# A change to a kernel

A Trainium2 kernel in raw Bass for eight cores. Each change is traced through the code before it is run; then its result is given, and at the end why.

## The inputs

From the reference program:

~~~python
D_MODEL = 1024
BATCH = 4
SEQ = 4096
DEPTH = 1
DEC_BATCH = 16
DEC_SEQ = 32
PAST_LEN = 1024
CHUNK = 64
N_HEADS = 16
N_KV_HEADS = 2
HEAD_DIM = 64
Q_PER_KV = N_HEADS // N_KV_HEADS
WINDOW = 128
WINDOW_CHUNKS = WINDOW // CHUNK
D_POOL = D_MODEL // 2
N_POOL_GROUPS = 4
POOL_GROUP = D_POOL // N_POOL_GROUPS
POOL_WINDOWS = (2, 4, 8, 16)
POOL_HIST = max(POOL_WINDOWS) - 1
D_Q = N_HEADS * HEAD_DIM
D_KV = N_KV_HEADS * HEAD_DIM
D_IN = D_POOL + D_Q + 2 * D_KV + 2 * D_MODEL
SPLITS = (D_POOL, D_POOL + D_Q, D_POOL + D_Q + D_KV, D_POOL + D_Q + 2 * D_KV, D_POOL + D_Q + 2 * D_KV + D_MODEL)
D_FF = 2816
EPS = 1e-6
kernel_name = "streaming_pool_swa_hybrid_step"
def setup_inputs(seed: int = 0) -> dict:
    key = jax.random.key(seed)
    ks = jax.random.split(key, 32)
    nrm = lambda i, shape, s: jax.random.normal(ks[i], shape, jnp.float32) * s
    gain = lambda i, shape: 1.0 + 0.05 * jax.random.normal(ks[i], shape, jnp.float32)
    L = DEPTH
    return {
        "x_prompt": nrm(0, (BATCH, SEQ, D_MODEL), 1.0),
        "x_sample": nrm(1, (DEC_BATCH, DEC_SEQ, D_MODEL), 1.0),
        "state_pool": nrm(2, (L, DEC_BATCH, POOL_HIST, D_POOL), 1.0),
        "cache_k": nrm(3, (L, DEC_BATCH, WINDOW, N_KV_HEADS, HEAD_DIM), 1.0),
        "cache_v": nrm(4, (L, DEC_BATCH, WINDOW, N_KV_HEADS, HEAD_DIM), 1.0),
        "norm_ffn1": gain(5, (L, D_MODEL)),
        "ffn1_w_in": nrm(6, (L, D_MODEL, 2 * D_FF), D_MODEL ** -0.5),
        "ffn1_w_out": nrm(7, (L, D_FF, D_MODEL), D_FF ** -0.5),
        "norm_mix": gain(8, (L, D_MODEL)),
        "w_in": nrm(9, (L, D_MODEL, D_IN), D_MODEL ** -0.5),
        "b_gate": nrm(10, (L, 2, D_MODEL), 0.1),
        "pool_w": nrm(11, (L, N_POOL_GROUPS, POOL_GROUP, POOL_GROUP), POOL_GROUP ** -0.5),
        "pool_b": nrm(12, (L, N_POOL_GROUPS, POOL_GROUP), 0.02),
        "pool_scale": gain(13, (L, D_POOL)),
        "q_norm": gain(14, (L, HEAD_DIM)),
        "k_norm": gain(15, (L, HEAD_DIM)),
        "sinks": nrm(16, (L, N_HEADS), 0.5),
        "w_pool_proj": nrm(17, (L, D_POOL, D_MODEL), D_POOL ** -0.5),
        "w_attn_proj": nrm(18, (L, D_Q, D_MODEL), D_Q ** -0.5),
        "w_out": nrm(19, (L, D_MODEL, D_MODEL), D_MODEL ** -0.5),
        "norm_ffn2": gain(20, (L, D_MODEL)),
        "ffn2_w_in": nrm(21, (L, D_MODEL, 2 * D_FF), D_MODEL ** -0.5),
        "ffn2_w_out": nrm(22, (L, D_FF, D_MODEL), D_FF ** -0.5),
    }
~~~

## The kernel

This version passes the check below. Parts that the changes do not touch are left out, as marked.

~~~python
import numpy as np
import concourse.bass as bass
import concourse.mybir as mybir
from concourse.bass_utils import run_bass_kernel_spmd
F32 = mybir.dt.float32
BF16 = mybir.dt.bfloat16
AF = mybir.ActivationFunctionType
ALU = mybir.AluOpType
D = 1024
KC = 8
DFF = 2816
NJ = 22
DIN = 3840
EPS = 1e-6
NG = 5
GW = 448
TOK = NG * GW
HALO = 128
MAIN = 2048
TM = TOK - HALO
NCH = TOK // 64
NSLOT = 7
BM = 22
BA = 29
BB = 37
BO = 45
BF2 = 49
NA = 71
QUARTERS = [list(range(0, 5)), list(range(5, 10)), list(range(10, 16)), list(range(16, 22))]
HEAD = {1: 5, 2: 2}
NCOL = 160
C_GQ, C_GK, C_BGA, C_BGB, C_PSC, C_PB, C_SINK, C_MASK, C_ZERO, C_EPS, C_INV, C_G1, C_G2, C_G3 = \
    0, 1, 2, 10, 18, 22, 26, 38, 39, 40, 44, 108, 116, 124
C0 = [GW * g for g in range(NG)]
MC0 = [HALO] + C0[1:]
MN = [GW - HALO] + [GW] * (NG - 1)
LOC = [HALO] + [0] * (NG - 1)
class Signal:
    def __init__(self, nc, name, counted, step=1):
        self.sem = nc.alloc_semaphore(name)
        self.name, self.step, self.count = name, step, 0
        self.now = {}
        self.values = counted.get(name)
        counted[name] = self.now
    def __call__(self, *event):
        assert event not in self.now, (self.name, event)
        self.count += self.step
        self.now[event] = self.count
        return self.sem, self.step
    def value(self, event):
        if self.values is None:
            return 1
        if not event:
            return max(self.values.values())
        return self.values[event]
class Engine:
    def __init__(self, engine):
        self.engine = engine
        self.met = {}
    def wait_ge(self, signal, *event):
        v = signal.value(event)
        if self.met.get(signal.name, 0) < v:
            self.engine.wait_ge(signal.sem, v)
            self.met[signal.name] = v
def ffn_steps(f):
    for qi, js in enumerate(QUARTERS):
        head = js[:HEAD[f]] if qi == 0 else []
        for g in range(NG):
            for j in head:
                yield "gu", qi, j, g
        for j in js[len(head):]:
            for g in range(NG):
                yield "gu", qi, j, g
        for g in range(NG):
            for m in range(KC):
                yield "op", qi, g, m
def mixer_steps():
    for g in range(NG):
        if g < NG - 1:
            seq = ["k", "v0", "u3", "q0", "v1", "q1", "u2", "q2y3", "q3", "u1", "q4y2", "q5", "u0", "q6y1", "q7y0"]
        else:
            seq = ["k", "v0", "u3", "v1", "q0", "u2", "q1y3", "u1", "q2y2", "u0", "q3y1", "q4y0", "q5", "q6", "q7"]
        for s in seq:
            y = (g - 1, int(s[3])) if len(s) > 2 and g else None
            yield s[0], g, int(s[1:2] or 0), y
UNITS = [("m", pc) for pc in range(2, NCH - 1)] + [("s", s) for s in range(2)]
NU = len(UNITS)
def program(counted):
    nc = bass.Bass("TRN2", target_bir_lowering=False)
    def din(name, shape):
        return nc.dram_tensor(name, list(shape), F32, kind="ExternalInput").ap()
    def dout(name, shape):
        return nc.dram_tensor(name, list(shape), F32, kind="ExternalOutput").ap()
# ... lines 94 to 114 left out
    xsp = nc.dram_tensor("xsp", [128, NG, KC, GW], F32, kind="Internal").ap()
    base = ((nc.sbuf_base + 63) // 64) * 64
    def at(name, shape, dt, off):
        esz = 4 if dt == F32 else 2
        n = esz
        for s in shape[1:]:
            n *= s
        assert off % 4 == 0 and off + n <= nc.sbuf_top, (name, off, n, nc.sbuf_top)
        return nc.alloc_sbuf_tensor_at(name, list(shape), dt, offset=off), off + ((n + 31) // 32) * 32
    def many(name, count, shape, dt, off):
        out = []
        for i in range(count):
            t, off = at("%s%d" % (name, i), shape, dt, off)
            out.append(t)
        return out, off
# ... lines 130 to 136 left out
    cv_, cur = at("colv", [128, NCOL], F32, cur)
    esk, cur = at("esk", [128, 12], F32, cur)
    bsc, cur = at("bsc", [128, 4], F32, cur)
    hbg, cur = at("hbg", [128, 16], F32, cur)
    dn, cur = at("dn", [128, 8], F32, cur)
    scr = cur
    NSQ = 4
# ... lines 144 to 146 left out
    m0 = cur
    sqa, e = at("sqa", [128, GW], F32, scr + NSQ * GW * 2)
    sqb, e = at("sqb", [128, GW], BF16, e)
    assert e <= scr + (NSQ + 3) * GW * 2
    PT, e = many("PT", 2, [128, 3, 512], BF16, scr)
    yt, e = at("yt", [128, 4, 128], BF16, e)
    tg, e = at("tg", [128, GW], F32, e)
    assert e <= m0
    tb, e = many("tb", 2, [128, GW], F32, scr)
    pb_, e = many("pb", 2, [128, GW], F32, e)
    assert e <= m0
    Abuf, e = at("Abuf", [128, 6, TOK], BF16, m0)
    Wo, e = many("Wo", 2, [128, 6, D], BF16, e)
    sqx, e = many("sqx", 8, [128, GW], BF16, e)
    qT, e = at("qT", [128, 8, TM], BF16, m0)
    mt_off = e
    x4 = x_off + 4 * KC * GW * 4
    mT = [None]
    for g in range(1, NG):
        t, e = at("mT%d" % g, [128, KC, GW], BF16, e)
        mT.append(t)
    ub, e = many("ub", 2, [128, 4, 16 + GW], F32, mt_off)
    SS, e = many("S", 4, [128, 16 + GW], F32, e)
    ktm, e = many("ktm", 2, [128, GW], BF16, e)
    vtm, e = many("vtm", 2, [128, 4, 128], BF16, e)
    kT, e = at("kT", [128, 2, NCH, 2, 64], BF16, x_off)
    Vb, e = at("Vb", [128, NCH, 2, 2, 65], BF16, e)
    ya, e = at("ya", [128, 4, TM], BF16, e)
    kfp, e = at("kfp", [128, 128], F32, e)
    kfs, e = at("kfs", [128, 64], F32, e)
    vfp, e = at("vfp", [128, 128], F32, e)
    vfs, e = at("vfs", [64, 128], F32, e)
    assert e <= x4
    ksT, e = at("ksT", [128, 2, 2, 2, 2, 64], BF16, x4)
    Vs, e = at("Vs", [128, 2, 2, 2, 2, 65], BF16, e)
    Vn, e = at("Vn", [64, 2, 2, 2, 65], BF16, e)
    kns, e = at("kns", [128, 2, 2, 2, 32], BF16, e)
    usT, e = at("usT", [128, 4, 96], F32, e)
    Su, e = many("Su", 2, [128, 96], F32, e)
    mT[0], e = at("mT0", [128, KC, GW - HALO], BF16, e)
    assert e <= ring_off
    ps = nc.alloc_psum_tensor("ps", [128, 8, 512], F32)
    psb = ps.bitcast(BF16)
    def signal(name, step=1):
        return Signal(nc, name, counted, step)
    GU = signal("gate_up")
    OP = signal("out_proj")
    ST = signal("norm_stat")
    PJ = signal("projection")
    QS = signal("qk_stat")
    YM = signal("pool_map")
    SC = signal("scores")
    PV = signal("attended")
    TR = signal("turned")
    GA = signal("gate_a")
    PA = signal("proj_a")
    GB = signal("gate_b")
    PB = signal("proj_b")
    MO = signal("mixer_out")
    ES = signal("sink_exp")
    SI = signal("silu")
    SQ = signal("square")
    LN = signal("norm_ln")
    RS = signal("norm_rstd")
    QQ = signal("qk_square")
    QL = signal("qk_ln")
    QR = signal("qk_rstd")
    EX = signal("exps")
    TG = signal("tanh_a")
    TB = signal("tanh_b")
    CO = signal("consts")
    MU = signal("gated")
    RE = signal("residual")
    HN = signal("normed")
    KN = signal("k_normed")
    VC = signal("v_copied")
    UC = signal("u_copied")
    YS = signal("pooled")
    YD = signal("pool_mapped")
    QN = signal("q_normed")
    DA = signal("denominator")
    DR = signal("reciprocal")
    YT = signal("weighted")
    QC = signal("q_replaced")
    MT = signal("mixed_a")
    PD = signal("gated_b")
    MA = signal("mixed")
    XO = signal("mixer_residual")
    KZ = signal("kv_cleared")
    KO = signal("kv_ones")
    SZ = signal("sample_cleared")
    SO = signal("sample_ones")
    UH = signal("u_halo")
    UA = signal("u_added")
    UD = signal("u_window")
    US = signal("u_sample")
    SA = signal("sample_added")
    SD = signal("sample_window")
    SS3 = signal("squares_summed")
    KP = signal("sample_keys")
    COL = signal("colv_in", 16)
    XIN = [[signal("x_in%d%d" % (g, hf), 16) for hf in range(2)] for g in range(NG)]
    RING = [signal("ring%d" % i, 16) for i in range(NSLOT)]
    WO = [signal("wo%d" % i, 16) for i in range(2)]
    IDN = signal("ident_in", 16)
    PWI = signal("pw_in", 16)
    XSP = [signal("x_spill%d" % g, 16) for g in range(NG)]
    XRE = [signal("x_back%d" % g, 16) for g in range(NG)]
    KSP = [signal("k_spread%d" % g, 16) for g in range(NG)]
    VSP = [signal("v_spread%d" % g, 16) for g in range(NG)]
    VNI = signal("v_new", 16)
    USI = signal("u_state", 16)
    CKI = signal("cache_in", 16)
    OUT = signal("outputs", 16)
    def slot(i):
        return ring[:, 2048 * (i % NSLOT):2048 * (i % NSLOT) + 2048]
    def wblk(i, na=8):
        return slot(i).rearrange("p (a b) -> p a b", a=na)
# ... lines 265 to 269 left out
        for kind, qi, a, b in ffn_steps(f):
# ... lines 271 to 279 left out
    for kind, g, i, y in list(mixer_steps()) + [("", NG, 0, (NG - 1, c)) for c in (3, 2, 1, 0)]:
# ... lines 281 to 295 left out
    def qk_done(s):
        return (KN, s[1]) if s[0] == "k" else (QN, s[1], s[2])
    def pe_program():
# ... lines 299 to 358 left out
        def qk_stat(s):
            n = GW if s[0] == "k" else MN[s[1]]
            x = qk_at[s]
            pe.wait_ge(QQ, *s)
            if x >= 2:
                pe.wait_ge(QL, *qk_steps[x - 2])
            else:
                pe.wait_ge(LN, 2, NG - 1)
            T.matmul(ps[:, 6 + x % 2, 0:n], lhsT=cb[:, 1, :], rhs=sqt[x % NSQ][:, 0:n], start=True,
                     stop=True).then_inc(*QS(*s))
        def pool_map(g, c):
            n = MN[g]
            bk = mix_bank["y", g, c]
            pe.wait_ge(PWI, "pw")
            pe.wait_ge(YS, g, c)
            if g == NG - 1:
                pe.wait_ge(YS, "sample", c, 1)
            if mix_empties["y", g, c]:
                pe.wait_ge(*mix_empties["y", g, c])
            T.matmul(ps[:, bk, 0:n], lhsT=Wpw[:, c, :], rhs=ya[:, c, MC0[g] - HALO:MC0[g] - HALO + n], start=True,
                     stop=True).then_inc(*YM(g, c))
        pe.wait_ge(RE, 1, 3, NG - 1, KC - 1)
        for x, (kind, g, i, y) in enumerate(mixer_steps()):
            if y:
                pool_map(*y)
            pe.wait_ge(HN, 2, g, KC - 1)
            bk = mix_bank[kind, g, i]
            if (kind, i) != ("v", 1) and mix_empties[kind, g, i]:
# ... lines 387 to 394 left out
            elif kind == "v":
                for t in (2 * i, 2 * i + 1):
                    t0 = C0[g] + 128 * t
                    M = 128 if t < 3 else 64
# ... lines 399 to 408 left out
            if x == 0:
                for kc in (6, 7):
                    stat(2, NG - 1, kc)
            if x and main_steps[x - 1] in qk_at:
                qk_stat(main_steps[x - 1])
        qk_stat(main_steps[-1])
        for c in (3, 2, 1, 0):
            pool_map(NG - 1, c)
        def scores(u):
            kind, x = UNITS[u]
            if u:
                pe.wait_ge(EX, u - 1)
            else:
                pe.wait_ge(QN, NG - 1, 7)
                pe.wait_ge(YD, NG - 1, 0)
                pe.wait_ge(QL, "q", NG - 1, 7)
            if kind == "m":
                pe.wait_ge(KSP[x // 7])
                for i in range(3):
                    for h in range(2):
                        mm = T.matmul(ps[:, i, 256 * h:256 * h + 256],
                                      lhsT=kT[:, h, x - 2 + i, :, :].rearrange("p a b -> p (a b)"),
                                      rhs=qT[:, 4 * h:4 * h + 4, 64 * x - HALO:64 * x - HALO + 64], start=True, stop=True)
                mm.then_inc(*SC(u))
            else:
                tm = TM - 64 + 32 * x
                pe.wait_ge(CKI)
                pe.wait_ge(KP)
                for i in range(2):
                    for h in range(2):
                        T.matmul(ps[:, 0, 256 * i + 128 * h:256 * i + 128 * h + 128],
                                 lhsT=ksT[:, x, h, i, :, :].rearrange("p a b -> p (a b)"),
                                 rhs=qT[:, 4 * h:4 * h + 4, tm:tm + 32], start=True, stop=True)
                for h in range(2):
                    mm = T.matmul(ps[0:64, 1, 128 * h:128 * h + 128], lhsT=kns[:, x, h, :, :].rearrange("p a b -> p (a b)"),
                                  rhs=qT[:, 4 * h:4 * h + 4, tm:tm + 32], start=True, stop=True)
                mm.then_inc(*SC(u))
        def attend(u):
            kind, x = UNITS[u]
            pt = PT[u % 2]
            pe.wait_ge(EX, u)
            if kind == "m":
                pe.wait_ge(VSP[(x - 2) // 7])
                pe.wait_ge(VSP[x // 7])
            else:
                pe.wait_ge(VNI)
            pe.wait_ge(KO)
            pe.wait_ge(SO)
            for h in range(2):
                if u:
                    pe.wait_ge(YT, u - 1, h)
                for b2 in range(2 if kind == "m" else 1):
                    o = ps[:, 3 + h, 130 * b2:130 * b2 + 130]
                    if kind == "m":
                        for i in range(3):
                            mm = T.matmul(o, lhsT=pt[:, i, 256 * h + 128 * b2:256 * h + 128 * b2 + 128],
                                          rhs=Vb[:, x - 2 + i, h, :, :].rearrange("k p e -> k (p e)"),
                                          start=(i == 0), stop=(i == 2))
                    else:
                        for i in range(2):
                            T.matmul(o, lhsT=pt[:, 0, 256 * i + 128 * h:256 * i + 128 * h + 128],
                                     rhs=Vs[:, x, i, h, :, :].rearrange("k p e -> k (p e)"), start=(i == 0), stop=False)
                        mm = T.matmul(o, lhsT=pt[0:64, 1, 128 * h:128 * h + 128],
                                      rhs=Vn[:, x, h, :, :].rearrange("k p e -> k (p e)"), start=False, stop=True)
                mm.then_inc(*PV(u, h))
        def turn(u):
            nb_ = 4 if UNITS[u][0] == "m" else 2
            pe.wait_ge(IDN, "ident")
            pe.wait_ge(YT, u, 1)
            if u:
                pe.wait_ge(QC, u - 1)
            for b in range(nb_):
                mm = T.transpose(out=psb[:, 5, 128 * b:128 * b + 128], in_=yt[:, b, :], identity=cb[:, 2, :])
            mm.then_inc(*TR(u))
        for it in range(40):
            c, g = it // NG, it % NG
            w = wblk(BA + c, 16)
            n = MN[g]
            if it < NU:
                scores(it)
            pe.wait_ge(RING[(BA + c) % NSLOT], "w", BA + c)
            if it:
                pe.wait_ge(TG, it - 1)
            for kc in range(KC):
                mm = T.matmul(ps[:, 6, 0:n], lhsT=w[:, kc, :], rhs=hT[:, kc, MC0[g]:MC0[g] + n], start=(kc == 0),
                              stop=(kc == KC - 1))
            mm.then_inc(*GA(it))
            if 0 <= it - 2 < NU:
                turn(it - 2)
            if 0 <= it - 1 < NU:
                attend(it - 1)
            if it:
                pe.wait_ge(MT, it - 1)
            pe.wait_ge(YD, g, 0)
            for x in range(4):
                mm = T.matmul(ps[:, 7, 0:n], lhsT=w[:, 8 + x, :], rhs=ya[:, x, MC0[g] - HALO:MC0[g] - HALO + n],
                              start=(x == 0), stop=(x == 3))
            mm.then_inc(*PA(it))
        for k in range(40):
            c, g = k // NG, k % NG
            w = wblk(BB + c, 16)
            n = MN[g]
            bg = 2 * (k % 4)
            pe.wait_ge(RING[(BB + c) % NSLOT], "w", BB + c)
            if k >= 4:
                pe.wait_ge(TB, k - 4)
            else:
                pe.wait_ge(MT, 39)
                pe.wait_ge(QC, NU - 1)
            for kc in range(KC):
                mm = T.matmul(ps[:, bg, 0:n], lhsT=w[:, kc, :], rhs=hT[:, kc, MC0[g]:MC0[g] + n], start=(kc == 0),
                              stop=(kc == KC - 1))
            mm.then_inc(*GB(k))
            if k >= 4:
                pe.wait_ge(PD, k - 4)
            for x in range(8):
                mm = T.matmul(ps[:, bg + 1, 0:n], lhsT=w[:, 8 + x, :], rhs=qT[:, x, MC0[g] - HALO:MC0[g] - HALO + n],
                              start=(x == 0), stop=(x == 7))
            mm.then_inc(*PB(k))
        for x in range(8 * NG):
            g, m = x // 8, x % 8
            n = MN[g]
# ... lines 531 to 546 left out
    def act_program():
        S, act = nc.scalar, Engine(nc.scalar)
# ... lines 549 to 602 left out
        act.wait_ge(COL, "colv")
        S.activation(out=esk[:], in_=cv_[:, C_SINK:C_SINK + 12], func=AF.Exp).then_inc(*ES("sinks"))
        for kc in range(KC):
            square(1, 0, kc)
# ... lines 607 to 609 left out
        def qk_rstd(s):
            x = qk_at[s]
            n = GW if s[0] == "k" else MN[s[1]]
            t = rst[x % 2]
            act.wait_ge(QS, *s)
            if x >= 2:
                act.wait_ge(*qk_done(qk_steps[x - 2]))
            else:
                act.wait_ge(HN, 2, NG - 1, KC - 1)
            S.activation(out=t[:, 0:n], in_=ps[:, 6 + x % 2, 0:n], func=AF.Ln,
                         bias=cv_[:, C_EPS:C_EPS + 1]).then_inc(*QL(*s))
            act.wait_ge(QL, *s)
            S.activation(out=t[:, 0:n], in_=t[:, 0:n], func=AF.Exp, scale=-0.5).then_inc(*QR(*s))
        for x, s in enumerate(main_steps):
            if s in qk_at:
# ... lines 625 to 629 left out
                else:
                    act.wait_ge(ST, 2, NG - 1, KC - 1)
                S.activation(out=sqt[i % NSQ][:, 0:n], in_=ps[:, mix_bank[s], 0:n], func=AF.Square).then_inc(*QQ(*s))
            if x and main_steps[x - 1] in qk_at:
                qk_rstd(main_steps[x - 1])
        qk_rstd(main_steps[-1])
        act.wait_ge(QN, NG - 1, 7)
        for it in range(40):
            if it < NU:
                kind, x = UNITS[it]
                pt = PT[it % 2]
                act.wait_ge(SC, it)
                if it >= 2:
                    act.wait_ge(PV, it - 2, 1)
                if kind == "m":
                    nh = max(0, 4 - x)
                    for a, z, col in ((0, nh, C_MASK), (nh, 3, C_ZERO)):
                        if z > a:
                            ex = S.activation(out=pt[:, a:z, :], in_=ps[:, a:z, :], func=AF.Exp, scale=0.125,
                                              bias=cv_[:, col:col + 1])
                    ex.then_inc(*EX(it))
                else:
                    S.activation(out=pt[:, 0, :], in_=ps[:, 0, :], func=AF.Exp, scale=0.125, bias=cv_[:, C_ZERO:C_ZERO + 1])
                    S.activation(out=pt[0:64, 1, 0:256], in_=ps[0:64, 1, 0:256], func=AF.Exp, scale=0.125,
                                 bias=cv_[0:64, C_ZERO:C_ZERO + 1]).then_inc(*EX(it))
            c, g = it // NG, it % NG
            n = MN[g]
            act.wait_ge(GA, it)
            act.wait_ge(CO, "gate bias")
            if it:
                act.wait_ge(MT, it - 1)
            S.activation(out=tg[:, 0:n], in_=ps[:, 6, 0:n], func=AF.Tanh, scale=0.5, bias=hbg[:, c:c + 1]).then_inc(*TG(it))
        act.wait_ge(MT, 39)
        for k in range(40):
            c, g = k // NG, k % NG
            n = MN[g]
            act.wait_ge(GB, k)
            if k >= 2:
                act.wait_ge(PD, k - 2)
            S.activation(out=tb[k % 2][:, 0:n], in_=ps[:, 2 * (k % 4), 0:n], func=AF.Tanh, scale=0.5,
                         bias=hbg[:, 8 + c:9 + c]).then_inc(*TB(k))
        for x in range(8 * NG):
            square(3, x // 8, x % 8)
# ... lines 673 to 677 left out
    def dve_program():
        V, dve = nc.vector, Engine(nc.vector)
# ... lines 680 to 684 left out
        dve.wait_ge(COL, "colv")
        V.tensor_tensor(out=bsc[:], in0=cv_[:, C_PB:C_PB + 4], in1=cv_[:, C_PSC:C_PSC + 4], op=ALU.mult).then_inc(*CO("pool bias"))
        V.tensor_scalar(out=hbg[:], in0=cv_[:, C_BGA:C_BGA + 16], scalar1=0.5, scalar2=None, op0=ALU.mult).then_inc(*CO("gate bias"))
        def normed(k, g, kc):
            lo, n, gcol = (LOC[g], MN[g], C_G3) if k == 3 else (0, GW, C_G1 if k == 1 else C_G2)
            dve.wait_ge(RS, k, g)
            if k == 1:
                dve.wait_ge(XIN[g][kc // 4], "x")
            V.scalar_tensor_tensor(
                out=hT[:, kc, C0[g] + lo:C0[g] + lo + n], in0=X[g][:, kc, lo:lo + n],
                scalar=cv_[:, gcol + kc:gcol + kc + 1], in1=rst[norm_at[k, g] % 2][:, 0:n], op0=ALU.mult,
                op1=ALU.mult).then_inc(*HN(k, g, kc))
# ... lines 697 to 733 left out
        def qk_normed(s):
            kind, g, i = s
            bk = mix_bank[s]
            rd = rst[qk_at[s] % 2]
            dve.wait_ge(QR, *s)
            if kind == "q":
                V.scalar_tensor_tensor(out=qT[:, i, MC0[g] - HALO:MC0[g] - HALO + MN[g]], in0=ps[:, bk, 0:MN[g]],
                                       scalar=cv_[:, C_GQ:C_GQ + 1], in1=rd[:, 0:MN[g]], op0=ALU.mult,
                                       op1=ALU.mult).then_inc(*QN(g, i))
                return
            if g >= 2:
                dve.wait_ge(KSP[g - 2])
            kn = V.scalar_tensor_tensor(out=ktm[g % 2][:], in0=ps[:, bk, 0:GW], scalar=cv_[:, C_GK:C_GK + 1],
                                        in1=rd[:, 0:GW], op0=ALU.mult, op1=ALU.mult)
            if g == NG - 1:
                dve.wait_ge(XSP[3], "x")
                V.scalar_tensor_tensor(out=kfp[:], in0=ps[:, bk, 256:384], scalar=cv_[:, C_GK:C_GK + 1],
                                       in1=rd[:, 256:384], op0=ALU.mult, op1=ALU.mult)
                kn = V.scalar_tensor_tensor(out=kfs[:], in0=ps[:, bk, 384:448], scalar=cv_[:, C_GK:C_GK + 1],
                                            in1=rd[:, 384:448], op0=ALU.mult, op1=ALU.mult)
            kn.then_inc(*KN(g))
        def pooled(g, c):
            b = ub[g % 2]
            nm = MN[g] if g < NG - 1 else GW - 64
            lo = MC0[g] - HALO
            dve.wait_ge(UD, g, c)
            dve.wait_ge(XSP[2], "x")
            dve.wait_ge(XSP[3], "x")
            dve.wait_ge(HN, 2, 3, KC - 1)
            V.scalar_tensor_tensor(out=ya[:, c, lo:lo + nm], in0=window(g, c)[:, 16:16 + nm], scalar=1.0 / 2 ** (c + 1),
                                   in1=b[:, c, 16:16 + nm], op0=ALU.mult, op1=ALU.subtract).then_inc(*YS(g, c))
        def pool_mapped(g, c):
            n, lo = MN[g], MC0[g] - HALO
            dve.wait_ge(YM, g, c)
            V.tensor_scalar(out=ya[:, c, lo:lo + n], in0=ps[:, mix_bank["y", g, c], 0:n],
                            scalar1=cv_[:, C_PSC + c:C_PSC + c + 1], scalar2=bsc[:, c:c + 1], op0=ALU.mult,
                            op1=ALU.add).then_inc(*YD(g, c))
        due = {}
        for x, (kind, g, i, y) in enumerate(mixer_steps()):
# ... lines 773 to 778 left out
            if (kind, i) == ("v", 1):
# ... lines 780 to 782 left out
                if g >= 2:
                    dve.wait_ge(VSP[g - 2])
                V.tensor_copy(out=vt[:, 0:3, :], in_=ps[:, bk, 0:384].rearrange("p (i d) -> p i d", i=3))
                vc = V.tensor_copy(out=vt[0:64, 3, :], in_=ps[0:64, bk, 384:512])
# ... lines 787 to 790 left out
            if kind == "u":
# ... lines 792 to 795 left out
                if g >= 2:
                    dve.wait_ge(YS, g - 2, i)
                    dve.wait_ge(UH, g - 1, i)
                V.tensor_copy(out=ub[g % 2][:, i, d0:d0 + n], in_=ps[:, mix_bank["u", g, i], 0:n]).then_inc(*UC(g, i))
                due[x + 4] = (g, i)
            if x in due:
                pooled(*due.pop(x))
            if x >= 2 and main_steps[x - 2] in qk_at:
                qk_normed(main_steps[x - 2])
        for s in main_steps[-2:]:
            qk_normed(s)
        assert not due
        for c in range(4):
            lo = MC0[NG - 1] - HALO + GW - 64
            dve.wait_ge(SD, c)
            for s in range(2):
                V.scalar_tensor_tensor(out=ya[:, c, lo + 32 * s:lo + 32 * s + 32],
                                       in0=Su[0 if c in (0, 2) else 1][:, 48 * s + 16:48 * s + 48], scalar=1.0 / 2 ** (c + 1),
                                       in1=usT[:, c, 48 * s + 16:48 * s + 48], op0=ALU.mult,
                                       op1=ALU.subtract).then_inc(*YS("sample", c, s))
        for c in (3, 2, 1, 0):
            pool_mapped(NG - 1, c)
        def replaced(u):
            kind, x = UNITS[u]
            nq, tm = (64, 64 * x - HALO) if kind == "m" else (32, TM - 64 + 32 * x)
            dve.wait_ge(TR, u)
            V.tensor_copy(out=qT[:, :, tm:tm + nq],
                          in_=psb[:, 5, 0:8 * nq].rearrange("p (m q) -> p m q", m=8)).then_inc(*QC(u))
        def weighted(u):
            kind, x = UNITS[u]
            nb_, e0 = (2, 0) if kind == "m" else (1, 8)
            k2 = 2 * nb_
            for h in range(2):
                v_ = ps[:, 3 + h, 0:65 * k2].rearrange("p (x e) -> p x e", e=65)
                d_ = dn[:, 4 * h:4 * h + k2]
                dve.wait_ge(ES, "sinks")
                dve.wait_ge(PV, u, h)
                if u:
                    dve.wait_ge(YT, u - 1, h)
                V.tensor_tensor(out=d_.unsqueeze(2), in0=v_[:, :, 64:65],
                                in1=esk[:, e0 + k2 * h:e0 + k2 * h + k2].unsqueeze(2), op=ALU.add).then_inc(*DA(u, h))
                dve.wait_ge(DA, u, h)
                V.reciprocal(out=d_, in_=d_).then_inc(*DR(u, h))
                dve.wait_ge(DR, u, h)
                if u:
                    dve.wait_ge(TR, u - 1)
                V.tensor_tensor(out=yt[:, nb_ * h:nb_ * h + nb_, :].rearrange("p b (x d) -> p (b x) d", d=64),
                                in0=v_[:, :, 0:64], in1=d_.unsqueeze(2).to_broadcast([128, k2, 64]),
                                op=ALU.mult).then_inc(*YT(u, h))
        dve.wait_ge(QS, "q", NG - 1, 7)
        dve.wait_ge(OUT, "pool s")
        for g in (NG - 2, NG - 1):
            dve.wait_ge(KSP[g])
            dve.wait_ge(VSP[g])
        dve.wait_ge(VNI)
        for it in range(40):
            c, g = it // NG, it % NG
            if 0 <= it - 2 < NU:
                replaced(it - 2)
            if 0 <= it - 1 < NU:
                weighted(it - 1)
            dve.wait_ge(PA, it)
            dve.wait_ge(TG, it)
            V.scalar_tensor_tensor(out=mT[g][:, c, :], in0=tg[:, 0:MN[g]], scalar=1.0, in1=ps[:, 7, 0:MN[g]], op0=ALU.add,
                                   op1=ALU.mult).then_inc(*MT(it))
        for k in range(40):
            c, g = k // NG, k % NG
            n = MN[g]
            p = pb_[k % 2][:, 0:n]
            dve.wait_ge(PB, k)
            dve.wait_ge(TB, k)
            if k >= 2:
                dve.wait_ge(MA, k - 2)
            V.scalar_tensor_tensor(out=p, in0=tb[k % 2][:, 0:n], scalar=1.0, in1=ps[:, 2 * (k % 4) + 1, 0:n], op0=ALU.add,
                                   op1=ALU.mult).then_inc(*PD(k))
            dve.wait_ge(PD, k)
            V.tensor_tensor(out=mT[g][:, c, :], in0=p, in1=mT[g][:, c, :], op=ALU.add).then_inc(*MA(k))
        for x in range(8 * NG):
            g, m = x // 8, x % 8
# ... lines 875 to 877 left out
            V.scalar_tensor_tensor(out=xs, in0=ps[:, x % 6, 0:MN[g]], scalar=0.5, in1=xs, op0=ALU.mult,
                                   op1=ALU.add).then_inc(*XO(x))
            if x >= 11:
                dve.wait_ge(XO, x - 11)
                normed(3, (x - 11) // 8, (x - 11) % 8)
        ffn(2)
    def window(g, c):
        pair = 2 * (u_at[g, c] % 2)
        return SS[pair] if c in (0, 2) else SS[pair + 1]
    u_at = {s: n for n, s in enumerate((g, i) for k, g, i in main_steps if k == "u")}
    u_steps = list(u_at)
    def pool_program():
        G, pool = nc.gpsimd, Engine(nc.gpsimd)
        def load(i):
            n = 1536 if BA <= i < BB else 2048
            G.dma_start(out=slot(i)[:, 0:n], in_=wst[i, :, 0:n]).then_inc(*RING[i % NSLOT]("w", i))
        def load_wo(f, qi):
            js = QUARTERS[qi]
            nh = (len(js) + 1) // 2
            src = wo1 if f == 1 else wo2
            for x, (a, z) in enumerate(((0, nh), (nh, len(js)))):
                G.dma_start(out=Wo[qi % 2][:, a:z, :], in_=src[:, js[0] + a:js[0] + z, :],
                            max_dma_last_dim=8192).then_inc(*WO[qi % 2](f, qi, x))
# ... lines 901 to 928 left out
        def windows(src, s0, s1, c, n, added, *key):
            z = G.tensor_tensor(out=s0[:, 1:n], in0=src[:, c, 1:n], in1=src[:, c, 0:n - 1], op=ALU.add)
            for lvl in range(1, c + 1):
                z.then_inc(*added(*key, lvl))
                pool.wait_ge(added, *key, lvl)
                a, b = (s0, s1) if lvl % 2 else (s1, s0)
                w = 2 ** lvl
                z = G.tensor_tensor(out=b[:, 2 * w - 1:n], in0=a[:, 2 * w - 1:n], in1=a[:, w - 1:n - w], op=ALU.add)
            return z
        for kind, g, i in main_steps:
# ... lines 939 to 958 left out
            if kind == "u":
# ... lines 960 to 964 left out
                if g:
                    pn = MN[g - 1]
                    G.tensor_copy(out=b[:, i, 0:16], in_=ub[1 - g % 2][:, i, pn:pn + 16]).then_inc(*UH(g, i))
                    pool.wait_ge(UH, g, i)
                if x >= 2:
                    pool.wait_ge(YS, *u_steps[x - 2])
                z = windows(b, s0, s1, i, 16 + nm, UA, g, i)
                if g == 0:
# ... lines 973 to 978 left out
                if g == NG - 1:
                    o = 16 + nm
                    pool.wait_ge(USI)
                    for s in range(2):
                        G.tensor_copy(out=usT[:, i, 48 * s + 16:48 * s + 48],
                                      in_=b[:, i, o + 32 * s:o + 32 * s + 32]).then_inc(*US(i, s))
            if g == NG - 1:
                for b in {("v", 1): [0], ("u", 0): [1, 2], ("q", 1): [3], ("q", 3): [4], ("q", 5): [5], ("q", 7): [6]}.get((kind, i), []):
                    pool.wait_ge(PJ, kind, g, i)
                    load(BA + b)
                if (kind, i) == ("q", 5):
                    pool.wait_ge(US)
                    for c in range(4):
                        if c:
                            pool.wait_ge(YS, "sample", c - 1, 1)
                        windows(usT, Su[0], Su[1], c, 96, SA, c).then_inc(*SD(c))
        pool.wait_ge(KSP[NG - 1])
        for s in range(2):
            for p in range(2):
                G.tensor_copy(out=kns[64 * p:64 * p + 64, s, :, p, :],
                              in_=kT[64 * p:64 * p + 64, :, NCH - 1, p, 32 * s:32 * s + 32]).then_inc(*KP(s, p))
                pool.wait_ge(KP, s, p)
        for c in range(8):
            pool.wait_ge(PA, 5 * c + 4)
            load(BA + c + NSLOT)
        for c in range(8):
            pool.wait_ge(PB, 5 * c + 4)
            load(BB + c + NSLOT)
        for x in range(8 * NG):
            g, kc = x // 8, x % 8
# ... lines 1009 to 1021 left out
            G.tensor_tensor(out=(sqb if kc == KC - 1 else sqa)[:, 0:n], in0=(sqt[0] if kc == 1 else sqa)[:, 0:n],
                            in1=sqt[kc % NSQ][:, 0:n], op=ALU.add).then_inc(*SS3(g, kc))
        pool.wait_ge(MO, 8 * NG - 1)
        for i in range(4):
            load(BO + i + NSLOT)
        ffn(2)
    def sp_program():
        Q, sp = nc.sync, Engine(nc.sync)
        Q.dma_start(out=cv_[:], in_=colv).then_inc(*COL("colv"))
        for g in range(NG):
            for hf in range(2):
                Q.dma_start(out=X[g][:, 4 * hf:4 * hf + 4, :], in_=xin[:, g, 4 * hf:4 * hf + 4, :]).then_inc(*XIN[g][hf]("x"))
        Q.dma_start(out=o_kc_s, in_=ck).then_inc(*OUT("kc"))
        Q.dma_start(out=o_vc_s, in_=cv).then_inc(*OUT("vc"))
        for g in range(NG):
            sp.wait_ge(RE, 1, 3, g, KC - 1)
            Q.dma_start(out=xsp[:, g, :, :], in_=X[g][:]).then_inc(*XSP[g]("x"))
        for kind, g, i in main_steps:
            if kind == "k":
# ... lines 1041 to 1047 left out
                for h in range(2):
                    for p in range(2):
                        Q.dma_start(out=kT[64 * p:64 * p + 64, h, ch0:ch0 + 7, p, :],
                                    in_=ktm[g % 2][64 * h:64 * h + 64, :].rearrange("p (c q) -> p c q", q=64)).then_inc(*KSP[g](h, p))
                if g == NG - 1:
                    Q.dma_start(out=o_k_p, in_=kfp[:]).then_inc(*OUT("k"))
                    Q.dma_start(out=o_kn_s, in_=kfs[:]).then_inc(*OUT("kn"))
            if (kind, i) == ("v", 1):
                vt = vtm[g % 2]
                sp.wait_ge(VC, g)
                if g == NG - 1:
                    Q.dma_start(out=o_v_p, in_=vfp[:]).then_inc(*OUT("v"))
                    Q.dma_start(out=o_vn_s, in_=vfs[:]).then_inc(*OUT("vn"))
                    sp.wait_ge(SO)
                    for s in range(2):
                        for p in range(2):
                            Q.dma_start(out=Vn[32 * p:32 * p + 32, s, :, p, 0:64],
                                        in_=vt[32 * s:32 * s + 32, 3, :].rearrange("q (h d) -> q h d", h=2)).then_inc(*VNI(s, p))
                sp.wait_ge(KO)
                for c2 in range(2):
                    ni = 4 if (c2 == 0 and g < NG - 1) else 3
                    if g == NG - 1 and c2 == 0:
                        ni = 3
                    for p in range(2):
                        for h in range(2):
                            Q.dma_start(out=Vb[64 * p:64 * p + 64, ch0 + c2:ch0 + c2 + 2 * ni - 1:2, h, p, 0:64],
                                        in_=vt[64 * c2:64 * c2 + 64, 0:ni, 64 * h:64 * h + 64]).then_inc(*VSP[g](c2, p, h))
            if (kind, g, i) == ("q", NG - 1, 5):
                o = 16 + GW - 64
                b = ub[(NG - 1) % 2]
                sp.wait_ge(UC, NG - 1, 0)
                sp.wait_ge(UH, NG - 1, 0)
                Q.dma_start(out=o_pool_p, in_=b[:, :, o - 16:o]).then_inc(*OUT("pool p"))
                Q.dma_start(out=o_pool_s, in_=b[:, :, o:o + 64]).then_inc(*OUT("pool s"))
        sp.wait_ge(PA, 39)
        sp.wait_ge(OUT, "pool s")
        for g in range(4):
            sp.wait_ge(XSP[g], "x")
            Q.dma_start(out=X[g][:], in_=xsp[:, g, :, :]).then_inc(*XRE[g]("x"))
        sp.wait_ge(MO, 7)
        sp.wait_ge(XSP[NG - 1], "x")
        Q.dma_start(out=X[NG - 1][:], in_=xsp[:, NG - 1, :, :]).then_inc(*XRE[NG - 1]("x"))
        for g in range(NG):
            step = 2 if g == NG - 1 else 4
            for m in range(step - 1, KC, step):
                a = m - step + 1
                sp.wait_ge(RE, 2, 3, g, m)
                Q.dma_start(out=y_out[:, g, a:m + 1, LOC[g]:LOC[g] + MN[g]],
                            in_=X[g][:, a:m + 1, LOC[g]:LOC[g] + MN[g]]).then_inc(*OUT("y", g, m))
        sp.wait_ge(OUT)
        Q.nop()
    pe_program()
# ... lines 1100 to 1104 left out
def build():
    counted = {}
    program(counted)
    return program(counted)
_NC_CACHE = {}
# ... lines 1110 to 1114 left out
    def kblk(a):
        k = a.shape[0] // 128
        return a.reshape(k, 128, a.shape[1]).transpose(1, 0, 2)
# ... lines 1118 to 1145 left out
    sp = f(inputs["state_pool"])[0]
# ... lines 1147 to 1198 left out
def assemble(results, n_cores=8):
    B = n_cores // 2
# ... lines 1201 to 1224 left out
def kernel(**inputs):
    if "nc" not in _NC_CACHE:
        _NC_CACHE["nc"] = build()
    nc = _NC_CACHE["nc"]
    maps = make_core_inputs(inputs)
    res = run_bass_kernel_spmd(nc, maps, core_ids=list(range(8)))
    return assemble(res.results)
~~~

## The check

Each version is built for the chip and then run in the instruction-level simulator with its race detector on. The run must end, and the outputs must be finite and agree with the reference within bounds. A version can fail by a data race, a semaphore race, a deadlock, NaN or inf, wrong values, a read of memory that it has not written, or a refusal by the build. The simulator fills memory that was never written with NaN and refuses most reads of bytes that still belong to an earlier tile. The race detector takes semaphore waits and drains, with what follows from them, as order. Queue order serves between TensorE's matmuls and transposes, except in the row-tile case below; on another engine it does not order a compute instruction's write after an earlier compute instruction's read, whatever the distance. It also counts as data races, when nothing orders them, two engines on one PSUM bank and 32-partition quadrant, reads included; two matmuls from different row tiles of one tiling mode into one bank and quadrant; and two Pool instructions in which different Q7 cores both read or both write the same 16 partitions, the cores being counted from each operand's start partition. A wait on an engine's compute instruction covers its earlier compute instructions. Most reads of SBUF or PSUM bytes last written under another tensor's name are refused, padding included.

## Change 1, to the kernel above

~~~diff
--- before.py
+++ after.py
@@ -83,6 +83,9 @@
         for s in seq:
             y = (g - 1, int(s[3])) if len(s) > 2 and g else None
             yield s[0], g, int(s[1:2] or 0), y
+GATES = [(0, 0), (0, 1), (1, 0), (1, 1), (2, 0), (2, 1), (0, 2), (0, 3), (0, 4), (1, 2), (1, 3), (1, 4),
+         (2, 2), (2, 3), (2, 4)] + [(c, g) for c in range(3, 8) for g in range(NG)]
+AHEAD = 3
 UNITS = [("m", pc) for pc in range(2, NCH - 1)] + [("s", s) for s in range(2)]
 NU = len(UNITS)
 def program(counted):
@@ -150,7 +153,7 @@
     assert e <= scr + (NSQ + 3) * GW * 2
     PT, e = many("PT", 2, [128, 3, 512], BF16, scr)
     yt, e = at("yt", [128, 4, 128], BF16, e)
-    tg, e = at("tg", [128, GW], F32, e)
+    tg0, e = at("tg0", [128, GW], F32, e)
     assert e <= m0
     tb, e = many("tb", 2, [128, GW], F32, scr)
     pb_, e = many("pb", 2, [128, GW], F32, e)
@@ -165,7 +168,10 @@
     for g in range(1, NG):
         t, e = at("mT%d" % g, [128, KC, GW], BF16, e)
         mT.append(t)
-    ub, e = many("ub", 2, [128, 4, 16 + GW], F32, mt_off)
+    mix_end = e
+    ub1, e = at("ub1", [128, 4, 16 + GW], F32, mt_off)
+    ub0, e = at("ub0", [128, 4, 16 + GW], F32, e)
+    ub = [ub0, ub1]
     SS, e = many("S", 4, [128, 16 + GW], F32, e)
     ktm, e = many("ktm", 2, [128, GW], BF16, e)
     vtm, e = many("vtm", 2, [128, 4, 128], BF16, e)
@@ -177,14 +183,16 @@
     vfp, e = at("vfp", [128, 128], F32, e)
     vfs, e = at("vfs", [64, 128], F32, e)
     assert e <= x4
-    ksT, e = at("ksT", [128, 2, 2, 2, 2, 64], BF16, x4)
+    ksT, e = at("ksT", [128, 2, 2, 2, 2, 64], BF16, e)
     Vs, e = at("Vs", [128, 2, 2, 2, 2, 65], BF16, e)
     Vn, e = at("Vn", [64, 2, 2, 2, 65], BF16, e)
     kns, e = at("kns", [128, 2, 2, 2, 32], BF16, e)
     usT, e = at("usT", [128, 4, 96], F32, e)
-    Su, e = many("Su", 2, [128, 96], F32, e)
     mT[0], e = at("mT0", [128, KC, GW - HALO], BF16, e)
+    tg1, e = at("tg1", [128, GW], F32, e)
     assert e <= ring_off
+    tg = [tg1, tg0]
+    Su, e = many("Su", 4, [128, 96], F32, mix_end)
     ps = nc.alloc_psum_tensor("ps", [128, 8, 512], F32)
     psb = ps.bitcast(BF16)
     def signal(name, step=1):
@@ -412,8 +420,6 @@
             if x and main_steps[x - 1] in qk_at:
                 qk_stat(main_steps[x - 1])
         qk_stat(main_steps[-1])
-        for c in (3, 2, 1, 0):
-            pool_map(NG - 1, c)
         def scores(u):
             kind, x = UNITS[u]
             if u:
@@ -480,23 +486,25 @@
             for b in range(nb_):
                 mm = T.transpose(out=psb[:, 5, 128 * b:128 * b + 128], in_=yt[:, b, :], identity=cb[:, 2, :])
             mm.then_inc(*TR(u))
-        for it in range(40):
-            c, g = it // NG, it % NG
+        for it, (c, g) in enumerate(GATES):
             w = wblk(BA + c, 16)
             n = MN[g]
-            if it < NU:
-                scores(it)
+            u = it - AHEAD
+            if 0 <= u < NU:
+                scores(u)
             pe.wait_ge(RING[(BA + c) % NSLOT], "w", BA + c)
             if it:
                 pe.wait_ge(TG, it - 1)
+            else:
+                pe.wait_ge(QL, "q", NG - 1, 7)
             for kc in range(KC):
                 mm = T.matmul(ps[:, 6, 0:n], lhsT=w[:, kc, :], rhs=hT[:, kc, MC0[g]:MC0[g] + n], start=(kc == 0),
                               stop=(kc == KC - 1))
             mm.then_inc(*GA(it))
-            if 0 <= it - 2 < NU:
-                turn(it - 2)
-            if 0 <= it - 1 < NU:
-                attend(it - 1)
+            if 0 <= u - 2 < NU:
+                turn(u - 2)
+            if 0 <= u - 1 < NU:
+                attend(u - 1)
             if it:
                 pe.wait_ge(MT, it - 1)
             pe.wait_ge(YD, g, 0)
@@ -504,6 +512,9 @@
                 mm = T.matmul(ps[:, 7, 0:n], lhsT=w[:, 8 + x, :], rhs=ya[:, x, MC0[g] - HALO:MC0[g] - HALO + n],
                               start=(x == 0), stop=(x == 3))
             mm.then_inc(*PA(it))
+            if it == 1:
+                for c in (3, 2, 1, 0):
+                    pool_map(NG - 1, c)
         for k in range(40):
             c, g = k // NG, k % NG
             w = wblk(BB + c, 16)
@@ -512,15 +523,23 @@
             pe.wait_ge(RING[(BB + c) % NSLOT], "w", BB + c)
             if k >= 4:
                 pe.wait_ge(TB, k - 4)
+            elif k == 0:
+                pe.wait_ge(EX, NU - 1)
+            elif k == 1:
+                pe.wait_ge(YT, NU - 1, 1)
+            elif k == 2:
+                pe.wait_ge(QC, NU - 1)
             else:
                 pe.wait_ge(MT, 39)
-                pe.wait_ge(QC, NU - 1)
             for kc in range(KC):
                 mm = T.matmul(ps[:, bg, 0:n], lhsT=w[:, kc, :], rhs=hT[:, kc, MC0[g]:MC0[g] + n], start=(kc == 0),
                               stop=(kc == KC - 1))
             mm.then_inc(*GB(k))
             if k >= 4:
                 pe.wait_ge(PD, k - 4)
+            else:
+                pe.wait_ge(QC, NU - 1)
+                pe.wait_ge(YT, NU - 1, 1)
             for x in range(8):
                 mm = T.matmul(ps[:, bg + 1, 0:n], lhsT=w[:, 8 + x, :], rhs=qT[:, x, MC0[g] - HALO:MC0[g] - HALO + n],
                               start=(x == 0), stop=(x == 7))
@@ -633,32 +652,36 @@
             if x and main_steps[x - 1] in qk_at:
                 qk_rstd(main_steps[x - 1])
         qk_rstd(main_steps[-1])
-        act.wait_ge(QN, NG - 1, 7)
-        for it in range(40):
-            if it < NU:
-                kind, x = UNITS[it]
-                pt = PT[it % 2]
-                act.wait_ge(SC, it)
-                if it >= 2:
-                    act.wait_ge(PV, it - 2, 1)
+        for it, (c, g) in enumerate(GATES):
+            u = it - AHEAD
+            if 0 <= u < NU:
+                kind, x = UNITS[u]
+                pt = PT[u % 2]
+                act.wait_ge(QN, NG - 1, 7)
+                act.wait_ge(SC, u)
+                if u >= 2:
+                    act.wait_ge(PV, u - 2, 1)
                 if kind == "m":
                     nh = max(0, 4 - x)
                     for a, z, col in ((0, nh, C_MASK), (nh, 3, C_ZERO)):
                         if z > a:
                             ex = S.activation(out=pt[:, a:z, :], in_=ps[:, a:z, :], func=AF.Exp, scale=0.125,
                                               bias=cv_[:, col:col + 1])
-                    ex.then_inc(*EX(it))
+                    ex.then_inc(*EX(u))
                 else:
                     S.activation(out=pt[:, 0, :], in_=ps[:, 0, :], func=AF.Exp, scale=0.125, bias=cv_[:, C_ZERO:C_ZERO + 1])
                     S.activation(out=pt[0:64, 1, 0:256], in_=ps[0:64, 1, 0:256], func=AF.Exp, scale=0.125,
-                                 bias=cv_[0:64, C_ZERO:C_ZERO + 1]).then_inc(*EX(it))
-            c, g = it // NG, it % NG
+                                 bias=cv_[0:64, C_ZERO:C_ZERO + 1]).then_inc(*EX(u))
             n = MN[g]
             act.wait_ge(GA, it)
             act.wait_ge(CO, "gate bias")
+            act.wait_ge(XSP[NG - 1], "x")
+            act.wait_ge(HN, 2, NG - 1, KC - 1)
             if it:
-                act.wait_ge(MT, it - 1)
-            S.activation(out=tg[:, 0:n], in_=ps[:, 6, 0:n], func=AF.Tanh, scale=0.5, bias=hbg[:, c:c + 1]).then_inc(*TG(it))
+                act.wait_ge(QN, NG - 1, 7)
+            if it >= 2:
+                act.wait_ge(MT, it - 2)
+            S.activation(out=tg[it % 2][:, 0:n], in_=ps[:, 6, 0:n], func=AF.Tanh, scale=0.5, bias=hbg[:, c:c + 1]).then_inc(*TG(it))
         act.wait_ge(MT, 39)
         for k in range(40):
             c, g = k // NG, k % NG
@@ -762,6 +785,14 @@
             dve.wait_ge(HN, 2, 3, KC - 1)
             V.scalar_tensor_tensor(out=ya[:, c, lo:lo + nm], in0=window(g, c)[:, 16:16 + nm], scalar=1.0 / 2 ** (c + 1),
                                    in1=b[:, c, 16:16 + nm], op0=ALU.mult, op1=ALU.subtract).then_inc(*YS(g, c))
+        def sample_pooled(c):
+            lo = MC0[NG - 1] - HALO + GW - 64
+            dve.wait_ge(SD, c)
+            for s in range(2):
+                V.scalar_tensor_tensor(out=ya[:, c, lo + 32 * s:lo + 32 * s + 32],
+                                       in0=sample_window(c)[:, 48 * s + 16:48 * s + 48], scalar=1.0 / 2 ** (c + 1),
+                                       in1=usT[:, c, 48 * s + 16:48 * s + 48], op0=ALU.mult,
+                                       op1=ALU.subtract).then_inc(*YS("sample", c, s))
         def pool_mapped(g, c):
             n, lo = MN[g], MC0[g] - HALO
             dve.wait_ge(YM, g, c)
@@ -799,22 +830,15 @@
                 V.tensor_copy(out=ub[g % 2][:, i, d0:d0 + n], in_=ps[:, mix_bank["u", g, i], 0:n]).then_inc(*UC(g, i))
                 due[x + 4] = (g, i)
             if x in due:
-                pooled(*due.pop(x))
+                pg, pc = due.pop(x)
+                pooled(pg, pc)
+                if pg == NG - 1:
+                    sample_pooled(pc)
             if x >= 2 and main_steps[x - 2] in qk_at:
                 qk_normed(main_steps[x - 2])
         for s in main_steps[-2:]:
             qk_normed(s)
         assert not due
-        for c in range(4):
-            lo = MC0[NG - 1] - HALO + GW - 64
-            dve.wait_ge(SD, c)
-            for s in range(2):
-                V.scalar_tensor_tensor(out=ya[:, c, lo + 32 * s:lo + 32 * s + 32],
-                                       in0=Su[0 if c in (0, 2) else 1][:, 48 * s + 16:48 * s + 48], scalar=1.0 / 2 ** (c + 1),
-                                       in1=usT[:, c, 48 * s + 16:48 * s + 48], op0=ALU.mult,
-                                       op1=ALU.subtract).then_inc(*YS("sample", c, s))
-        for c in (3, 2, 1, 0):
-            pool_mapped(NG - 1, c)
         def replaced(u):
             kind, x = UNITS[u]
             nq, tm = (64, 64 * x - HALO) if kind == "m" else (32, TM - 64 + 32 * x)
@@ -843,21 +867,28 @@
                                 in0=v_[:, :, 0:64], in1=d_.unsqueeze(2).to_broadcast([128, k2, 64]),
                                 op=ALU.mult).then_inc(*YT(u, h))
         dve.wait_ge(QS, "q", NG - 1, 7)
-        dve.wait_ge(OUT, "pool s")
-        for g in (NG - 2, NG - 1):
-            dve.wait_ge(KSP[g])
-            dve.wait_ge(VSP[g])
-        dve.wait_ge(VNI)
-        for it in range(40):
-            c, g = it // NG, it % NG
-            if 0 <= it - 2 < NU:
-                replaced(it - 2)
-            if 0 <= it - 1 < NU:
-                weighted(it - 1)
+        dve.wait_ge(XSP[NG - 1], "x")
+        dve.wait_ge(UH, NG - 1, 0)
+        for it, (c, g) in enumerate(GATES):
+            u = it - AHEAD
+            if 0 <= u - 2 < NU:
+                replaced(u - 2)
+            if 0 <= u - 1 < NU:
+                weighted(u - 1)
+            if g == 2:
+                dve.wait_ge(US, 0, 1)
+                dve.wait_ge(OUT, "pool s")
+                for x in (NG - 2, NG - 1):
+                    dve.wait_ge(KSP[x])
+                    dve.wait_ge(VSP[x])
+                dve.wait_ge(VNI)
             dve.wait_ge(PA, it)
             dve.wait_ge(TG, it)
-            V.scalar_tensor_tensor(out=mT[g][:, c, :], in0=tg[:, 0:MN[g]], scalar=1.0, in1=ps[:, 7, 0:MN[g]], op0=ALU.add,
+            V.scalar_tensor_tensor(out=mT[g][:, c, :], in0=tg[it % 2][:, 0:MN[g]], scalar=1.0, in1=ps[:, 7, 0:MN[g]], op0=ALU.add,
                                    op1=ALU.mult).then_inc(*MT(it))
+            if it == 1:
+                for c in (3, 2, 1, 0):
+                    pool_mapped(NG - 1, c)
         for k in range(40):
             c, g = k // NG, k % NG
             n = MN[g]
@@ -884,6 +915,9 @@
     def window(g, c):
         pair = 2 * (u_at[g, c] % 2)
         return SS[pair] if c in (0, 2) else SS[pair + 1]
+    def sample_window(c):
+        pair = 2 * (u_at[NG - 1, c] % 2)
+        return Su[pair] if c in (0, 2) else Su[pair + 1]
     u_at = {s: n for n, s in enumerate((g, i) for k, g, i in main_steps if k == "u")}
     u_steps = list(u_at)
     def pool_program():
@@ -982,16 +1016,14 @@
                     for s in range(2):
                         G.tensor_copy(out=usT[:, i, 48 * s + 16:48 * s + 48],
                                       in_=b[:, i, o + 32 * s:o + 32 * s + 32]).then_inc(*US(i, s))
+                    pool.wait_ge(US, i, 1)
+                    if i < 2:
+                        pool.wait_ge(YS, "sample", i + 2, 1)
+                    windows(usT, Su[2 * (x % 2)], Su[2 * (x % 2) + 1], i, 96, SA, i).then_inc(*SD(i))
             if g == NG - 1:
                 for b in {("v", 1): [0], ("u", 0): [1, 2], ("q", 1): [3], ("q", 3): [4], ("q", 5): [5], ("q", 7): [6]}.get((kind, i), []):
                     pool.wait_ge(PJ, kind, g, i)
                     load(BA + b)
-                if (kind, i) == ("q", 5):
-                    pool.wait_ge(US)
-                    for c in range(4):
-                        if c:
-                            pool.wait_ge(YS, "sample", c - 1, 1)
-                        windows(usT, Su[0], Su[1], c, 96, SA, c).then_inc(*SD(c))
         pool.wait_ge(KSP[NG - 1])
         for s in range(2):
             for p in range(2):
@@ -999,7 +1031,7 @@
                               in_=kT[64 * p:64 * p + 64, :, NCH - 1, p, 32 * s:32 * s + 32]).then_inc(*KP(s, p))
                 pool.wait_ge(KP, s, p)
         for c in range(8):
-            pool.wait_ge(PA, 5 * c + 4)
+            pool.wait_ge(PA, GATES.index((c, NG - 1)))
             load(BA + c + NSLOT)
         for c in range(8):
             pool.wait_ge(PB, 5 * c + 4)
@@ -1080,6 +1112,7 @@
                 Q.dma_start(out=o_pool_p, in_=b[:, :, o - 16:o]).then_inc(*OUT("pool p"))
                 Q.dma_start(out=o_pool_s, in_=b[:, :, o:o + 64]).then_inc(*OUT("pool s"))
         sp.wait_ge(PA, 39)
+        sp.wait_ge(MT, 39)
         sp.wait_ge(OUT, "pool s")
         for g in range(4):
             sp.wait_ge(XSP[g], "x")
~~~

### Trace

1. Hunks in order.
 - `GATES` (40 pairs (c,g)) and `AHEAD = 3` replace the c-major gate order.
 - `tg` becomes `tg0` (scratch) and `tg1` (after `mT0`). `ub1` takes the first place at `mt_off`, `ub0` the second. `ksT` starts at the end of `vfs`. `Su` has four tiles at `mix_end`.
 - PE: `pool_map(4,c)` moves after PA(1); scores, turn and attend lag by `u = it - 3`; waits of the first four k trips are split.
 - ACT: the same lag, two tg buffers, XSP[4] and HN waits.
 - DVE: `sample_pooled` in the main loop, `pool_mapped(4,c)` after MT(1), the "pool s"/KSP/VSP/VNI waits move to `g == 2`.
 - Pool: sample windows per u step; BA reloads wait on `GATES.index`. SP: an extra MT 39 wait.

2. Space in the X area, bytes from `x_off`. kT 17920, Vb 18208 (padded), ya 16896, and kfp/kfs/vfp/vfs 1792 end at 54816, below x4 = 57344. ksT ends at 56864, Vs 58944, Vn 60000, kns 60512, usT 62048, mT0 67168, tg1 68960. `ring_off` is 71680, so the assert holds. `Su` adds 1536 bytes past mT4: m0+62464 to m0+64000. Abuf, Wo and sqx end at m0+58624, so Su shares bytes with nothing. Its only limit is `sbuf_top`; lines 130 to 136 are left out, so that total cannot be formed.

3. ksT now lies wholly in X[3] (43008 to 57344), and Vs straddles. Who guarantees that the spill XSP[3] has read X[3] before ksT is cleared? The clearing lines are left out. Printed lines give a path: `pooled` waits `XSP[3]` and `HN, 2, 3`, and Pool waits `YS, *u_steps[x - 2]` in each u step, so either engine has that order after its first few u steps. Whether the clear comes after those is not printed. At the far end, XRE[3] waits PA 39, after the last attend (it = 37), which covers the PE reads.

4. Is the GATES order complete? 6 + 9 + 25 = 40 unique pairs. NU = 32 + 2 = 34. Last scores at it = 36, attend(33) at 37, turn(33) and replaced(33) at 38: all inside 40.

5. PSUM at the start. qk steps number 45; x = 44 used bank 6, x = 43 bank 7. GA(0) writes bank 6 after `pe.wait_ge(QL, "q", NG - 1, 7)`, which covers both Ln reads. `pool_map(4,c)` keeps `mix_empties`, and its step list is unchanged. scores(0) at it = 3 waits QN(4,7) and YD(4,0), the last of c = 3,2,1,0, so the mixer's banks are drained.

6. Could pool_map at it = 1 deadlock? PE issues PA(0), PA(1), then the four maps. DVE does MT(0), MT(1), then waits YM. Of the YD counts, PA(0) and PA(1) need only YD(0,0) and YD(1,0). PA(2) needs MT(1). scores(0) needs YD(4,0), which DVE reaches without PA(2). First g = 4 gate is it = 8. No cycle.

7. Middle trip, it = 20, u = 17: PE scores(17) waits EX(16), issued by ACT at it = 19; turn(15) waits YT(15,1), from DVE at 19, and QC(14), at 19; attend(16) waits EX(16) and YT(15,h). DVE's replaced(15) and weighted(16) wait TR(15) and PV(16), both issued by PE before PA(20). This closes.

8. tg buffers. it = 0 writes tg1 inside X[4]: ACT waits XSP[4] and HN(2,4,7). it = 1 writes tg0, which overlays scratch that may hold rst: QN(4,7) is waited at `if it:`. Reuse waits MT(it-2). DVE reads `tg[it % 2]` after TG(it). tg1's last read is MT(38), before MO 7 and the XRE[4] reload.

9. mT over the mixer buffers, from `mt_off`: ub1 0–7424, ub0 to 14848, S to 22272, ktm to 24064, vtm to 26112; mT1 0–7168, mT2 to 14336, mT3 to 21504, mT4 to 28672. MT(1) writes mT1 over ub1. Are ub1's g = 3 readers done? DVE waits UH(4,0), Pool's last tail copy from ub1. Pool waited YS(3,0) at u index 17 and UH(4,0) is at index 19, so DVE's own reads are covered too. The pool outputs read ub0 only.
 MT(6), the first g = 2, waits US(0,1), the last increment in order i = 3..0, behind Pool's window operations on ub0 and S. It also waits "pool s", KSP/VSP 3 and 4, and VNI. DVE's own reads by pooled(4,c) come before YS, which PE awaits before YM, which DVE awaits. g = 3 and 4 come later.
 mT0 at it = 0 is covered by XSP[4] and the HN, QS chain.

10. Sample windows. u indices 16..19 give i = 3,2,1,0; pairs Su[0,1], Su[2,3], Su[0,1], Su[2,3]. `windows` ends in s0 for c = 0, 2 and s1 for c = 1, 3, as `sample_window` selects. Before i = 1 Pool waits YS(sample,3,1); before i = 0, YS(sample,2,1). That covers DVE's reads and, through SD, Pool's own. usT: `USI` and `US, i, 1` are waited; its state columns are filled before the first read.
 Cycle? In g = 4, u3, u2, u1, u0 are steps 2, 5, 7, 9. (Steps counted from k = 0 give v0 = 1, u3 = 2, v1 = 3, q0 = 4, u2 = 5, q1 = 6.) DVE pools c = 3 at step 6, before UC(4,1) at 7; Pool's u1 needs both. DVE copies UC(4,0) at step 9 and then pools c = 2; Pool's u0 needs those. Neither engine waits on its own future. The issue line of USI is left out; Pool waited for it at this place already.

11. Weights. BA+7 (slot 1) loads after PA(8), where (0,4) is the last use of c = 0; c = 1 ends at 11, c = 2 at 14, c = 3 at 19. All seven first blocks are preloaded, so c = 0..2 interleaved need no reload.

12. k trips. k = 0: bank 0 after EX(33), bank 1 after that too. k = 1: bank 2 is covered by EX, bank 3 by YT(33,1). k = 2: bank 4 by the same YT, bank 5 by QC(33). k = 3: banks 6 and 7 by MT(39), behind TG(39). Every early PB waits QC(33), so qT is final. ACT still waits MT 39 before tb overwrites PT. MA(0) rereads mT0 written by MT(0): PE waited MT(38) before PB(0), so the order exists.

13. OUT: does a later output increment meet the DVE wait? SP issues the y outputs after PA 39, MT 39 and RE(2,…); DVE waits "pool s" at it = 6. It cannot.

14. Weighing: no printed line breaks an order, count or operand rule. The riskiest new access is mT1 over ub1 at it = 1, closed by `dve.wait_ge(UH, NG - 1, 0)`. What remains open is the unseen clear of ksT in X[3] and the 1536 bytes at `mix_end`. The forecast is a pass.

Verdict before the run: it passes the check (chance of passing: 77 in 100).

### Result

The version passed the check. It also gave the right result on a Trainium2 chip.

## Why change 1 passed

A near version deadlocked:

~~~text
DeadlockException: Deadlock detected!
simulate(): machine quiescent with 5 timeline(s) still parked — deadlock:
  Core 0: DVE waits for PL, PL waits for DVE.
  Core 0: DVE is stuck at I-12419 (EventSemaphore, just before kernel.py:786): u_window (Sem149) is 19 and must be >= 20. PL I-14577 (TensorTensor, kernel.py:963) would add 1, but comes 7 instructions after I-14570, where PL is stuck.
  Core 0: PL is stuck at I-14570 (EventSemaphore, just before kernel.py:963): pooled (Sem132) is 19 and must be >= 22. DVE I-12420 (TensorScalarPtr, kernel.py:786) would add 1, but comes 1 instruction after I-12419, where DVE is stuck; 8 more instructions would add to it.
[cut]
~~~

From that version to this one:

~~~diff
--- before.py
+++ after.py
@@ -831,5 +831,8 @@
                 due[x + 4] = (g, i)
             if x in due:
-                pooled(*due.pop(x))
+                pg, pc = due.pop(x)
+                pooled(pg, pc)
+                if pg == NG - 1:
+                    sample_pooled(pc)
             if x >= 2 and main_steps[x - 2] in qk_at:
                 qk_normed(main_steps[x - 2])
@@ -837,6 +840,4 @@
             qk_normed(s)
         assert not due
-        for c in (3, 2, 1, 0):
-            sample_pooled(c)
         def replaced(u):
             kind, x = UNITS[u]
~~~

The easiest place to break was the loop between DVE and Pool over the sample windows. Pool now reuses a pair of `Su` tiles two u steps later, so for `i < 2` it waits `pool.wait_ge(YS, "sample", i + 2, 1)` inside the loop that also raises UD. DVE therefore has to issue those sample increments without needing a later UD.

The lines that keep it right are `if pg == NG - 1:` and `sample_pooled(pc)`, directly after `pooled(pg, pc)`. Recounted, YS is 16 after four groups, 17 after (4,3), and 18 and 19 after sample 3. (4,2) makes 20, and sample 2 makes 21 and 22. Pool's waits are then 19 and 22. DVE meets them at steps 6 and 9 of the last group, needing from Pool's work on that group only UD and SD of c = 3 and c = 2, which Pool issues before those two waits.

In the near version `sample_pooled(c)` stood after the loop, so sample 3 ended at 22, behind all 20 `pooled` increments. The message shows this: `pooled` is 19 and must be >= 22, while DVE needs `u_window` 20, which is UD(4,0). Only the wait for `YS, "sample", 3, 1` asks for 22, so Pool is at the sample window of i = 1, before it can issue UD(4,0).

The deciding rule is queue order: the Trainium skill's page "PSUM — Partial Sum Buffer" says that the VectorE and GpSimdE queues are strictly first in, first out. So a wait can never be met by an increment that stands behind a peer's wait which itself needs a later instruction of the waiting engine.

The trace in hindsight. The forecast was right. Step 10 decided it: it placed `pooled` for c = 3 at DVE step 6, before UC(4,1) at 7, and c = 2 at step 9 after UC(4,0), so no engine waits on its own future. The clear of `ksT` in step 3 and the space at `mix_end` in step 2 rested on left-out lines, as did `ring_off` being 71680 and Su sharing bytes with nothing. The passing check settles the space and shows that the clear raised no fault. Step 10 also took the issue of USI from left-out lines; the run did end.

To carry over. When a buffer-reuse wait moves into a producer's loop, recount the awaited value in the consumer's program order, and check that the consumer reaches that increment before any wait on something the producer issues later.
